# Two-layer conditioned transformer with local, latent and sliding-window attention and gated feed-forward

A Trainium2 kernel in Tile, and a series of changes to it. Each change is traced through the code, then its result is given.

The kernel runs two transformer layers over 512 latent and 256 context tokens, with features on the partitions and tokens on the free axis. TensorE multiplies float32r high and low parts into PSUM, ScalarE and VectorE do the normalisation, softmax and evacuation, and DMAs on the sync queue stream the projection weight panels through `wr`, from which `load_w` or `load_start` makes a high and low pair, in `wh`/`wl` unless another tag is given. Attention is written as Python generators: `attend` interleaves the score half of one job, the weighted half of the job before it, and steps of the FIFO `side_work`, which holds projections and the final scaling of finished pairs. All SBUF tiles come from one pool, each tag with its own slot count, and each PSUM tag has a count in `PBUFS`. Dependencies between accesses produce the semaphores, and a tile waits for a slot until every access to an earlier holder is done.

## The inputs

The reference program's inputs, by name, type and shape:

~~~text
x: float32 [1, 512, 1024]
c: float32 [1, 1024]
ctx: float32 [1, 256, 1024]
c_ctx: float32 [1024]
mod_w: float32 [2, 1024, 6144]
mod_b: float32 [2, 6144]
even_w_in: float32 [1, 1024, 1952]
mla_q_norm: float32 [1, 256]
mla_kv_norm: float32 [1, 128]
mla_w_q_up: float32 [1, 256, 768]
mla_w_uk: float32 [1, 8, 128, 64]
mla_w_uv: float32 [1, 8, 128, 64]
na_rel_bias: float32 [1, 8, 15, 31]
even_w_out: float32 [1, 1024, 1024]
odd_w_in: float32 [1, 1024, 1280]
swa_sinks: float32 [1, 16]
odd_w_out: float32 [1, 1024, 1024]
ffn_w_gate_up: float32 [2, 1024, 5632]
ffn_w_down: float32 [2, 2816, 1024]
final_norm: float32 [1024]
~~~

## The kernel

This version passes the check below.

~~~python
from collections import deque
from contextlib import ExitStack, contextmanager
import numpy as np
import concourse.bass as bass
from concourse import mybir
from concourse._compat import with_exitstack
F32 = mybir.dt.float32
F32R = mybir.dt.float32r
AF = mybir.ActivationFunctionType
ALU = mybir.AluOpType
AX = mybir.AxisListType
P = 128
D = 1024
KT = D // P
NL = 512
NX = 256
NT = NL + NX
GW = 64
CB = 16
NBLK = 4
EPS = 1e-6
BIG = -1e30
NFF = 22
CHUNKS = ((0, 6), (6, 6), (12, 5), (17, 5))
MLA_SCALE = 96.0 ** -0.5
LOWEST = -3.0e38
LATS = slice(0, NL)
CTXS = slice(NL, NT)
BUFS = dict(b=24, part=4, st=12, wr=3, wh=3, wl=3, p=8, ph=4, pl=4, sm=10, nb=2)
PBUFS = dict(s=3, t=2, o=1, d=2)
LAG = 1
EV = "ldr"
WHEN = 1
QF = 1
NR = "nb"
LATER = 300
PE_MODS = ((0, 1), (0, 4))
SCALES = (1, 1, 1, 1, 0, 0, 0, 0)
KEEP = 1
OUTQ = 1
E0, E1, EF = 1, 1, 0
ORDER = ("q", "q01", "q2k", "nm")
COPY = ("vva", "vva", "vva")
L3 = 50
SCHED = dict(schedule_with_timeline_sim=True)
TURN = ("t", "ttd", "ttd")
LOWER = 50
HB = 0
HF = 0
LOE = {(0, 2, 0): None, (0, 2, 1): 1, (0, 5, 0): None, (0, 5, 1): 1, (1, 2, 0): None, (1, 2, 1): None, (1, 5, 0): None, (1, 5, 1): None}
PATTERN = ("fbsfbsfbsfs",) * 3
BG = ((1, 2, 1, 1, 0), 4, (2, 0), (0, 0))
STEPS = ((6, 10, 8, 10), 3, 4)
HALVES = (slice(0, 256), slice(256, 512))
SWAP8 = [(i // 16) * 16 + (i % 16 + 8) % 16 for i in range(32)]
SWAP16 = [(i + 16) % 32 for i in range(32)]
def span(n):
    return max(0, n - 1), min(NBLK, n + 2)
@with_exitstack
def hybrid_kernel(ctx: ExitStack, tc, I, out):
    nc = tc.nc
    sb = ctx.enter_context(tc.tile_pool(name="sb", bufs=1))
    ps = ctx.enter_context(tc.tile_pool(name="ps", bufs=1, space=bass.MemoryType.PSUM))
    dr = ctx.enter_context(tc.tile_pool(name="dr", bufs=1, space=bass.MemoryType.DRAM))
    count = [0]
    def T(tag, shape, dt=F32):
        count[0] += 1
        return sb.tile(shape, dt, tag=tag, name=f"{tag}_{count[0]}", bufs=BUFS.get(tag, 1))
    def B(dt=F32, tag="b"):
        return T(tag, [P, NT], dt)
    def PS(tag):
        count[0] += 1
        return ps.tile([P, 512], F32, tag=tag, name=f"ps{tag}_{count[0]}", bufs=PBUFS[tag])
    ring = [0]
    def PG():
        ring[0] += 1
        return PS("stsdtsd"[ring[0] % 7])
    def dma(o, i):
        return nc.sync.dma_start(f(o), f(i))
    V, S, G, PE = nc.vector, nc.scalar, nc.gpsimd, nc.tensor
    def f(ap):
        return ap.bitcast(F32) if ap.dtype == F32R else ap
    def const(name, shape, dt=F32):
        t = T(name if dt is F32 else "nb", shape, F32)
        dma(t, I[name])
        if dt is F32:
            return t
        r = T(name + "_r", shape, dt)
        S.copy(r, t)
        return r
    cond_col, pick = T("cond_col", [P, KT, 32]), T("pick", [P, 2])
    dma(cond_col, I["cond_col"])
    dma(pick, I["pick"])
    cond = T("cond", [P, 2, D])
    X = [B() for _ in range(KT)]
    for k in range(KT):
        dma(X[k][:, LATS], I["xc"][k, :, LATS])
    modb = const("modb", [P, 96])
    ident_r = const("ident", [P, P], F32R)
    def load_cond():
        for v in range(2):
            dma(cond[:, v, :], I["cond"][v].partition_broadcast(P))
            S.activation(cond[:, v, :], cond[:, v, :], AF.Silu)
    ident = f(ident_r)
    eps = T("eps", [P, 1])
    V.memset(eps, EPS)
    ones = T("ones", [P, P])
    V.memset(ones, 1.0)
    zeros = T("zeros", [P, 1])
    G.memset(zeros, 0.0)
    S.activation(cond_col, cond_col, AF.Silu)
    MOD = {}
    dense = [True]
    def mods_pe(l, comp, get):
        one = float(comp in (1, 4))
        for v in range(2):
            MOD[l, comp, v] = T(f"mod{l}{comp}{v}", [P, 8])
        for c in range(4):
            o = get()
            for k in range(KT):
                if k % 2 == 0:
                    w = T("st", [P, 512]) if comp == 1 else T(("ph", "pl")[k // 2 % 2], [P, 512])
                    dma(w, I["mod_wp"][PE_MODS.index((l, comp)), c, k // 2])
                g = slice(32 * (k % 4), 32 * (k % 4) + 32)
                PE.matmul(o[g, :NX], cond_col[:, k], w[:, NX * (k % 2) : NX * (k % 2) + NX], start=k < 4, stop=k > 3)
            t, d = T("p", [P, NX]), get()
            S.copy(t, o[:, :NX])
            for m in range(2):
                PE.matmul(d[:, 2 * m : 2 * m + 2], t[:, m * P : (m + 1) * P], pick, start=True, stop=True)
            for v in range(2):
                r = MOD[l, comp, v][:, 2 * c : 2 * c + 2]
                at = l * 48 + comp * 8 + 2 * c
                V.scalar_tensor_tensor(r, d[:, :4].rearrange("p (m x) -> p m x", x=2)[:, :, v], one,
                                       modb[:, at : at + 2], op0=ALU.add, op1=ALU.add)
                for m in range(2):
                    MOD[l, comp, v, 2 * c + m] = r[:, m : m + 1]
            yield
    def mod_tile(l, comp, m, vecs):
        at, ts, one = l * 48 + comp * 8 + m, {}, float(comp in (1, 4))
        for v in vecs:
            if m == 0:
                MOD[l, comp, v] = T(f"mod{l}{comp}{v}", [P, 8])
            ts[v] = MOD[l, comp, v][:, m : m + 1]
        if dense[0]:
            rs, ws = [], []
            for i in range(2):
                w, c = T(("ph", "pl")[i], [P, 512]), slice(512 * i, 512 * i + 512)
                dma(w, I["mod_w"][at, :, c])
                if 0 in vecs:
                    junk = T("p", [P, 512], mybir.dt.bfloat16)
                    V.tensor_tensor_reduce(out=junk, in0=w, in1=cond[:, 0, c], op0=ALU.mult, op1=ALU.add, scale=1.0,
                                           scalar=ts[0] if i else 0.0, accum_out=ts[0])
                ws.append(w)
            if 0 in vecs:
                V.scalar_tensor_tensor(ts[0], ts[0], one, modb[:, at : at + 1], op0=ALU.add, op1=ALU.add)
                MOD[l, comp, 0, m] = ts[0]
                yield
            if 1 in vecs:
                for i, w in enumerate(ws):
                    rs.append(T("part", [P, 1]))
                    G.tensor_tensor(w, w, cond[:, 1, 512 * i : 512 * i + 512], op=ALU.mult)
                    S.activation(w, w, AF.Identity, accum_out=rs[i])
                V.tensor_tensor(ts[1], rs[0], rs[1], op=ALU.add)
                V.scalar_tensor_tensor(ts[1], ts[1], one, modb[:, at : at + 1], op0=ALU.add, op1=ALU.add)
                MOD[l, comp, 1, m] = ts[1]
                yield
            return
        w = T("wr", [P, D])
        dma(w, I["mod_w"][at])
        for v, t in ts.items():
            junk = T("pl", [P, D], mybir.dt.bfloat16)
            V.tensor_tensor_reduce(out=junk, in0=w, in1=cond[:, v, :], op0=ALU.mult, op1=ALU.add, scale=1.0, scalar=0.0,
                                   accum_out=t)
            V.scalar_tensor_tensor(t, t, one, modb[:, at : at + 1], op0=ALU.add, op1=ALU.add)
            MOD[l, comp, v, m] = t
            yield
    def component(l, comp):
        if (l, comp) in PE_MODS:
            yield from mods_pe(l, comp, PG if dense[0] else PQ)
            return
        for m in range(KT):
            yield from mod_tile(l, comp, m, (0, 1))
    def all_mods():
        for comp in (2, 4, 3, 5):
            yield from component(0, comp)
        for comp in (1, 0):
            yield from component(1, comp)
        for comp in (2, 4, 3, 5):
            for m in range(KT):
                yield from mod_tile(1, comp, m, (0,))
    mods = all_mods()
    def bg(n=1):
        for _ in range(n):
            next(mods, None)
    def mod(*which):
        while which not in MOD:
            bg()
        return MOD[which]
    def load_w(src, kt, m, eng=None, tag=None):
        r = T("wr", [P, kt * m])
        dma(r, src)
        h, lo = (B(F32R, tag)[:, : kt * m] if tag else T(x, [P, kt * m], F32R) for x in ("wh", "wl"))
        S.copy(h, r)
        (G if eng else V).tensor_tensor(lo, r, f(h), op=ALU.subtract)
        return tuple(x.rearrange("p (k m) -> p k m", k=kt) for x in (h, lo))
    def mm3(outs, w, mov, first=True, last=True):
        wh, wl = w
        n = len(mov)
        for o, c in outs:
            for k, (mh, ml) in enumerate(mov):
                PE.matmul(o, wh[:, k], mh[:, c], start=first and k == 0, stop=False)
                PE.matmul(o, wh[:, k], ml[:, c], start=False, stop=False)
                PE.matmul(o, wl[:, k], mh[:, c], start=False, stop=last and k == n - 1)
    def banks(cols, get, rows=P):
        return [(get()[:rows, : c.stop - c.start], c) for c in cols]
    def PQ():
        return PS("d")
    outs = [0, None]
    def PO():
        if PBUFS["o"] > 1:
            return PS("o")[:, :NX]
        outs[0] += 1
        return outs[1][:, HALVES[outs[0] % 2]]
    def split(src, eng=None, dst=None):
        p, n = src.shape
        h, lo = dst or (B(F32R), B(F32R))
        S.copy(h[:p, :n], src)
        (eng or V).tensor_tensor(lo[:p, :n], src, f(h[:p, :n]), op=ALU.subtract)
        return h, lo
    def square_sum(acc, src, c, tag="p", eng=None):
        n = c.stop - c.start
        t = B(tag=tag)
        S.activation(t[:, :n], src[:, c], AF.Square)
        if acc is None:
            return t
        (eng or V).tensor_tensor(acc[:, :n], acc[:, :n], t[:, :n], op=ALU.add)
        return acc
    def rstd(acc, nfeat, c, r, get=PQ, tag="p"):
        n = c.stop - c.start
        m, d = n // P, get()
        col, diag = T("sm", [P, 6, 2]), B(tag=tag)
        col = col.rearrange("p a b -> p (a b)")[:, :m]
        for i in range(m):
            PE.matmul(d[:, i : i + 1], acc[:, i * P : (i + 1) * P], ones[:, :1], start=True, stop=True)
        S.activation(col, d[:, :m], AF.Sqrt, bias=eps, scale=1.0 / nfeat)
        V.reciprocal(col, col)
        V.tensor_tensor(diag[:, :n].rearrange("p (a b) -> p a b", b=P), ident.unsqueeze(1).to_broadcast([P, m, P]),
                        col.unsqueeze(2).to_broadcast([P, m, P]), op=ALU.mult)
        for i in range(0, n, 512):
            w = min(512, n - i)
            d = get()
            PE.matmul(d[:, :w], ones, diag[:, i : i + w], start=True, stop=True)
            S.copy(r[:, c.start + i : c.start + i + w], d[:, :w])
    def rms(srcs, c, r, get=PQ, tag="p"):
        acc = None
        for s in srcs:
            acc = square_sum(acc, s, c, tag)
        rstd(acc, P * len(srcs), c, r, get, tag)
    def modulate(dst, src, k, r, l, comp, v, c, eng=None):
        t = B(tag="p")
        h, lo = dst
        sc, sh = mod(l, comp + 1, v, k), mod(l, comp, v, k)
        V.scalar_tensor_tensor(t[:, c], src[:, c], sc, r[:, c], op0=ALU.mult, op1=ALU.mult)
        S.activation(h[:, c], t[:, c], AF.Identity, bias=sh, scale=1.0)
        V.scalar_tensor_tensor(lo[:, c], t[:, c], sh, f(h[:, c]), op0=ALU.add, op1=ALU.subtract)
    class Norm:
        def __init__(self, src, use, eng=None):
            self.src, self.use, self.eng, self.acc, self.r = src, use, eng, None, None
        def add(self, k, c):
            self.acc = square_sum(self.acc if k else None, self.src[k], c, eng=self.eng)
        def rest(self, acc, c, v):
            self.r = self.r or B(tag=NR)
            rstd(acc, D, c, self.r, PG)
            yield
            for k in range(KT):
                self.use(k, self.r, c, v)
                yield
    def modulated(src, l, comp, eng=None):
        res = []
        def use(k, r, c, v):
            if k == len(res):
                res.append((B(F32R), B(F32R)))
            modulate(res[k], src[k], k, r, l, comp, v, c, eng)
        return Norm(src, use, eng), res
    def rope(dst, src, tabs, swap, scale=1.0, tag="b", eng=None):
        p = src.shape[0]
        x, y = B(tag=tag), B(tag=tag)
        S.activation(x[:p, LATS], src, AF.Copy, scale=scale)
        V.stream_shuffle(y[:p, LATS], x[:p, LATS], mask=swap)
        eng = eng or G
        eng.tensor_tensor(x[:p, LATS], x[:p, LATS], tabs[:p, 0, :], op=ALU.mult)
        eng.tensor_tensor(y[:p, LATS], y[:p, LATS], tabs[:p, 1, :], op=ALU.mult)
        eng.tensor_tensor(dst, x[:p, LATS], y[:p, LATS], op=ALU.add)
    def finish_pair(po, dn, nq):
        rc, hl = T("sm", [P, 6, 2]), T("sm", [P, 6, 4], F32R)
        h, lo = (hl.rearrange("p q (s x) -> p q s x", x=2)[:, :nq, :, x] for x in range(2))
        V.reciprocal(rc[:, :nq], dn[:, :nq])
        V.tensor_copy(h, rc[:, :nq])
        V.tensor_tensor(lo, rc[:, :nq], f(h), op=ALU.subtract)
        for q0, n in ((0, 4), (4, 2))[: 1 if nq == 4 else 2]:
            c = slice(q0 * P, (q0 + n) * P)
            d = PS("t")
            for i in range(n):
                PE.matmul(d[:4, i * P : (i + 1) * P], hl[:, q0 + i, :], ident_r, start=True, stop=True)
            rows = T("pl", [P, 512], F32R)
            S.copy(rows[:4, : n * P], d[:4, : n * P])
            d = PS("t")
            PE.matmul(d[:, : n * P], sel, rows[:4, : n * P], start=True, stop=True)
            V.tensor_tensor(po[:, c], po[:, c], d[:, : n * P], op=ALU.mult)
    turns, phase = [0], [0]
    def copy(dst, src):
        turns[1:] = [turns[1] + 1] if turns[1:] else [1]
        if COPY[phase[0]][turns[1] % len(COPY[phase[0]])] == "v":
            V.tensor_copy(dst, src)
        else:
            S.copy(dst, src)
    def turned(blocks):
        n = len(blocks) * P
        turns[0] += 1
        o = PS(TURN[phase[0]][turns[0] % len(TURN[phase[0]])])
        for i, b in enumerate(blocks):
            PE.transpose(o[:, i * P : (i + 1) * P], b, ident)
        t = T(("ph", "pl")[turns[0] % 2], [P, 512])
        copy(t[:, :n], o[:, :n])
        return t
    def units_of(blocks, qtiles):
        units, cur = [], []
        for kt in sorted({kt for _, kt in blocks}, key=lambda kt: (kt < 4, kt)):
            qs = [q for q in qtiles if (q, kt) in blocks]
            if len(cur) + len(qs) > 4:
                units.append(cur)
                cur = []
            cur += [(kt, q) for q in qs]
        return units + [cur]
    def weighted(o, lanes):
        us = [units_of(blocks, qs) for _, blocks, qs in lanes]
        for n in range(len(us[0])):
            parts = [turned([blocks[q, kt] for kt, q in us[i][n]]) for i, (_, blocks, _) in enumerate(lanes)]
            at = 0
            while at < len(us[0][n]):
                for i, (v, _, qs) in enumerate(lanes):
                    kt, q = us[i][n][at]
                    w = sum(1 for x in us[i][n] if x[0] == kt)
                    r = slice(64 * i, 64 * i + 64)
                    c = slice((q - qs[0]) * P, (q - qs[0] + w) * P)
                    first, last = (n, at) == (0, 0), n == len(us[i]) - 1 and at + w == len(us[i][n])
                    PE.matmul(o[r, c], v(kt), parts[i][:, at * P : (at + w) * P], start=first, stop=last)
                at += w
            yield
    def exps(p, c, nm, dn):
        S.activation(p[:, c], p[:, c], AF.Exp, bias=nm, scale=-1.0, accum_out=dn)
    def take(p, c, s, bias, start, nm):
        V.tensor_tensor_reduce(out=p[:, c], in0=s, in1=bias, op0=ALU.add, op1=ALU.min, scale=-1.0, scalar=start,
                               accum_out=nm)
    class Head:
        def __init__(self, side, scores, v, reach, bias, start, sums, mins):
            self.side, self.scores, self.v, self.reach, self.bias, self.start = side, scores, v, reach, bias, start
            self.dn = lambda q: sums[:, q, side : side + 1]
            self.mx = lambda q: mins[:, q, side : side + 1]
    def latent_lane(h, qs, blocks):
        sc = PS("s")
        for i, n in enumerate(qs):
            h.scores(sc[:, i * NX : (i + 1) * NX], n, CTXS)
        for i, n in enumerate(qs):
            a, z = h.reach(n)
            w = (z - a) * P
            s = PS("s")[:, :w]
            h.scores(s, n, slice(a * P, z * P))
            p = B(tag="p")
            take(p, slice(w, w + NX), sc[:, i * NX : (i + 1) * NX], zeros.to_broadcast([P, NX]), h.start, h.mx(n))
            take(p, slice(0, w), s, h.bias(n), h.mx(n), h.mx(n))
            exps(p, slice(0, w + NX), h.mx(n), h.dn(n))
            for j, kt in enumerate([*range(a, z), 4, 5]):
                blocks[n, kt] = p[:, j * P : (j + 1) * P]
            yield True
    def context_lane(h, qs, blocks):
        sc, p = PS("s"), B(tag="p")
        for i, n in enumerate(qs):
            c = slice(i * NX, (i + 1) * NX)
            h.scores(sc[:, c], n, CTXS)
            take(p, c, sc[:, c], zeros.to_broadcast([P, NX]), -LOWEST, h.mx(n))
            exps(p, c, h.mx(n), h.dn(n))
            for j in range(2):
                blocks[n, 4 + j] = p[:, i * NX + j * P : i * NX + (j + 1) * P]
        yield True
    def job(lanes, use, then=None):
        all_blocks = [{} for _ in lanes]
        for (h, qs), blocks in zip(lanes, all_blocks):
            yield from (latent_lane if qs[0] < 4 else context_lane)(h, qs, blocks)
        yield False
        o = PO()
        yield from weighted(o, [(h.v, blocks, qs) for (h, qs), blocks in zip(lanes, all_blocks)])
        use(o)
        if then:
            beside(then)
    def pair_jobs(hs, po, ctx_q, then):
        for qs in (((4, 5),) if ctx_q else ()) + ((0, 1), (2, 3)):
            c = slice(qs[0] * P, qs[0] * P + NX)
            yield job([(h, qs) for h in hs], lambda o, c=c: S.copy(po[:, c], o), then if qs[0] == 2 else None)
    def head_jobs(h, po, then):
        r = slice(64 * h.side, 64 * h.side + 64)
        for qs in ((4,), (5,)), ((0, 1), (2, 3)):
            def use(o, qs=qs):
                for i, x in enumerate(qs):
                    c = slice(x[0] * P, (x[-1] + 1) * P)
                    S.copy(po[r, c], o[64 * i : 64 * i + 64, : c.stop - c.start])
            yield job([(h, x) for x in qs], use, then if qs[0][0] == 0 else None)
    @contextmanager
    def shifted(by):
        tc.cur_priority += by
        yield
        tc.cur_priority -= by
    side_work, lower = deque(), [LOWER]
    def step(n=1):
        for _ in range(n):
            while side_work:
                try:
                    with shifted(lower[0]):
                        next(side_work[0])
                    break
                except StopIteration:
                    side_work.popleft()
    def drain(gen=None):
        while side_work and (gen is None or gen in side_work):
            step()
    rate, len_jobs = [(0, 0)], [1]
    def attend(jobs, lag=LAG):
        todo = deque()
        outs[1] = PS("o") if PBUFS["o"] == 1 else None
        for j in jobs:
            n, units = rate[0]
            bg(int(len_jobs[0] * units) - int((len_jobs[0] - 1) * units))
            len_jobs[0] += 1
            pattern = PATTERN[phase[0]]
            sides, back, front = pattern.count("s"), todo.popleft() if len(todo) >= lag else None, True
            i = 0
            for x in pattern:
                if x == "s":
                    step((i + 1) * n // sides - i * n // sides)
                    i += 1
                elif x == "f":
                    front = front and next(j)
                elif back:
                    back = None if next(back, back) is back else back
            while front:
                front = next(j)
            if back:
                for _ in back:
                    pass
            todo.append(j)
        for j in todo:
            for _ in j:
                pass
    def new_q():
        return [T("st", [P, NT], F32R) for _ in range(2)]
    def new_k():
        return [(T("st", [P, NT], F32R), T("st", [P, NT], F32R)) for _ in range(2)]
    def put_q(ts, scale):
        def use(src, c):
            for side, t in enumerate(ts):
                r, x = slice(64 * side, 64 * side + 64), slice(64 - 64 * side, 128 - 64 * side)
                if scale is None:
                    S.copy(t[r, c], src[r])
                    G.tensor_tensor(t[x, c], src[r], f(t[r, c]), op=ALU.subtract)
                    continue
                S.activation(t[r, c], src[r], AF.Copy, scale=scale)
                V.scalar_tensor_tensor(t[x, c], src[r], scale, f(t[r, c]), op0=ALU.mult, op1=ALU.subtract)
        return use
    def put_k(ks):
        def use(src, c):
            for side, (k1, k2) in enumerate(ks):
                r, x = slice(64 * side, 64 * side + 64), slice(64 - 64 * side, 128 - 64 * side)
                S.copy(k1[r, c], src[r])
                S.copy(k1[x, c], src[r])
                V.tensor_tensor(k2[r, c], src[r], f(k1[r, c]), op=ALU.subtract)
                V.tensor_tensor(k2[x, c], src[r], f(k1[r, c]), op=ALU.subtract)
        return use
    def put(t, rows=P, scale=1.0):
        def use(src, c):
            S.activation(t[:rows, c], src, AF.Copy, scale=scale)
        return use
    def stacked_scores(t1, ks):
        def scores(o, q, keys):
            x = t1[:, q * P : (q + 1) * P]
            PE.matmul(o, x, ks[0][:, keys], start=True, stop=False)
            PE.matmul(o, x, ks[1][:, keys], start=False, stop=True)
        return scores
    r = B(tag="nb")
    rms(X, LATS, r, lambda: PS("t"))
    A = [(B(F32R), B(F32R)) for _ in range(KT)]
    def load_start(k):
        w = T("wr", [P, 768])
        dma(w, I["w_start"][k])
        return split(w, dst=(T("wh", [P, 768], F32R), T("wl", [P, 768], F32R)))
    def three(o, a, b, first, last):
        PE.matmul(o, a[0], b[0], start=first, stop=False)
        PE.matmul(o, a[0], b[1], start=False, stop=False)
        PE.matmul(o, a[1], b[0], start=False, stop=last)
    def start_products(k, c, ov, oqk):
        w = load_start(k)
        wv = [x[:, :512] for x in w]
        for i, o in enumerate(ov):
            tok = slice(c.start + i * P, c.start + (i + 1) * P)
            three(o, [x[:, tok] for x in A[k]], wv, k == 0, k == KT - 1)
        for i, o in enumerate(oqk):
            three(o, [x[:, 512 + i * P : 640 + i * P] for x in w], [x[:, c] for x in A[k]], k == 0, k == KT - 1)
    def project(src, use, cols=(LATS, CTXS), m=P, every=2, eng=None, w=None, get=PQ):
        w = w or load_w(src, KT, m, eng)
        for c in cols:
            o, _ = banks([c], get, m)[0]
            for k in range(KT):
                mm3([(o, c)], (w[0][:, k : k + 1], w[1][:, k : k + 1]), A[k : k + 1], k == 0, k == KT - 1)
                if k % every == every - 1:
                    yield
            use(o, c)
    def put_vs(vs, kt, o):
        for p in range(4):
            copy(vs[p][:, kt * P : (kt + 1) * P], o[:, p * P : (p + 1) * P])
    def keys_of(v, side):
        return lambda kt: v[:, kt * P + 64 * side : kt * P + 64 * side + 64]
    ov = [PS("s"), PS("s"), PS("s"), PS("t")]
    oqk = [PS("d"), PS("d")]
    turn = [0]
    def PM():
        turn[0] += 1
        return PS("ot"[turn[0] % 2])
    scales = mods_pe(0, 1, PM)
    for k in range(KT):
        for _ in range(SCALES[k]):
            next(scales)
        if k == 0:
            load_cond()
        shift = mod_tile(0, 0, k, (0, 1))
        next(shift)
        modulate(A[k], X[k], k, r, 0, 0, 0, LATS)
        if WHEN == 0:
            next(shift)
        if WHEN == 3 and k:
            next(last)
        last = shift
        start_products(k, LATS, ov, oqk)
        if WHEN == 1:
            next(shift)
    if WHEN == 3:
        next(last)
    sel = const("sel", [4, P], F32R)
    VN = [B() for _ in range(4)]
    sets = [(new_q(), new_k()) for _ in range(2)]
    put_q(sets[0][0], 0.125)(oqk[0], LATS)
    put_k(sets[0][1])(oqk[1], LATS)
    for t in range(4):
        put_vs(VN, t, ov[t])
    first = [project(I["w_in0"][1], put_q(sets[1][0], 0.125)), project(I["w_in0"][5], put_k(sets[1][1]))]
    for g in first:
        for _ in range(4):
            next(g)
    tc.cur_priority += LATER
    for k in range(KT):
        dma(X[k][:, CTXS], I["xc"][k, :, CTXS])
    rms(X, CTXS, r, lambda: PS("t"))
    for k in range(KT):
        modulate(A[k], X[k], k, r, 0, 0, 1, CTXS)
    tc.cur_priority -= LATER
    ov = [PS("s"), PS("s")]
    oqk = [PS("s")[:, :NX], PS("t")[:, :NX]]
    for k in range(KT):
        start_products(k, CTXS, ov, oqk)
    put_q(sets[0][0], 0.125)(oqk[0], CTXS)
    put_k(sets[0][1])(oqk[1], CTXS)
    for t in range(2):
        put_vs(VN, 4 + t, ov[t])
    def beside(gen):
        side_work.append(gen)
        return gen
    def nb_tiles(h):
        ts = [T("nb", [P, 640]) for _ in range(2)]
        for i in range(2):
            dma(ts[i], I["nb"][h, i])
        cut = (slice(0, 256), slice(256, 640), slice(0, 384), slice(384, 640))
        return lambda n: ts[n // 2][:, cut[n]]
    def put_rope(t, tabs, swap, rows=P, scale=1.0, tag="b", eng=None):
        def use(src, c):
            if c is LATS:
                rope(t[:rows, c], src, tabs, swap, scale, tag, eng)
            else:
                S.activation(t[:rows, c], src, AF.Copy, scale=scale)
        return use
    def gained(groups):
        d, m = PQ(), NT // P
        n = m * len(groups)
        col = T("sm", [P, 6, 2]).rearrange("p a b -> p (a b)")[:, :n]
        for i, (tiles, _) in enumerate(groups):
            acc = None
            for t in tiles:
                s = B()
                S.activation(s, t, AF.Square, scale=(P * len(tiles)) ** -0.5)
                if acc is not None:
                    V.tensor_tensor(s, s, acc, op=ALU.add)
                acc = s
            for j in range(m):
                PE.matmul(d[:, i * m + j : i * m + j + 1], acc[:, j * P : (j + 1) * P], ones[:, :1], start=True, stop=True)
        S.activation(col, d[:, :n], AF.Sqrt, bias=eps)
        V.reciprocal(col, col)
        yield
        for i, (tiles, g0) in enumerate(groups):
            diag, r = B(), B()
            V.tensor_tensor(diag.rearrange("p (a b) -> p a b", b=P), ident.unsqueeze(1).to_broadcast([P, m, P]),
                            col[:, i * m : i * m + m].unsqueeze(2).to_broadcast([P, m, P]), op=ALU.mult)
            for c in (LATS, CTXS):
                d = PQ()
                PE.matmul(d[:, : c.stop - c.start], ones, diag[:, c], start=True, stop=True)
                S.copy(r[:, c], d[:, : c.stop - c.start])
            res = []
            for j, t in enumerate(tiles):
                V.scalar_tensor_tensor(t, t, gains[:, g0 + j : g0 + j + 1], r, op0=ALU.mult, op1=ALU.mult)
                res.append(split(t, V))
            groups[i] = res
            yield
    rope0 = const("rope0", [P, 2, NL])
    gains = const("mla_gain", [P, 3])
    ON, lat_raw, kr = [], [None] * 3, []
    def na_operands(p):
        sets.append((new_q(), new_k()))
        yield from project(I["w_in0"][p], put_q(sets[p][0], 0.125))
        yield from project(I["w_in0"][p + 4], put_k(sets[p][1]))
    def latent_raw(i):
        lat_raw[i] = B()
        yield from project(I["w_in0"][8 + i], put(lat_raw[i]))
    def finish(po, sums, nq):
        finish_pair(po, sums, nq)
        yield
    def cut(w, a, m):
        return w[0][:, :, a : a + m], w[1][:, :, a : a + m]
    def up(w, mov, use):
        for c in (LATS, CTXS):
            o = banks([c], PQ)
            mm3(o, w, mov)
            use(*o[0])
            yield
    VM, KR, QR, KA, QA, ready = [], [], [], [], ([], []), []
    kn, qn, wu = [], [], {}
    ROPE, NOPE, USED = (slice(64, 96), slice(32, 64)), (slice(0, 64), slice(64, 128)), (slice(0, 96), slice(0, 128))
    def latent_key():
        kr.append(B())
        yield from project(I["w_kr"], put_rope(kr[0], rope0, SWAP8, 32, tag="p"), m=32)
    def latent_norms():
        groups = [(lat_raw[2:], 2), (lat_raw[:2], 0)]
        yield from gained(groups)
        wu["ckv"], wu["cq"] = groups
    def mla_prepare():
        wu["kv"] = load_w(I["w_ukv"], 2, 512, G)
        w = load_w(I["w_qr"], 2, 256, G)
        wu["qn"] = load_w(I["w_qn"], 2, 512, G)
        KR.extend(split(kr[0][:32, :NT], V))
        VM.extend(B() for _ in range(4))
        yield
        yield from pair_ups(0)
        for i in range(2):
            t = B()
            yield from up(cut(w, i * P, P), wu["cq"], put_rope(t, rope0, SWAP8, scale=MLA_SCALE, eng=V if "r" in EV and i == 0 else None))
            QR.append(split(t, V))
            if i == 0:
                ready.append(latent_operands(0))
    def pair_ups(p):
        kn.append(B())
        qn.append(B())
        wk = wu["kv"]
        yield from up(cut((wk[0][:, 0:1], wk[1][:, 0:1]), p * P, P), wu["ckv"], put(kn[p]))
        yield from up(cut(wu["qn"], p * P, P), wu["cq"], put(qn[p], scale=MLA_SCALE))
        for t0, n in ((0, 4), (4, 2)):
            o = PQ()
            for i in range(n):
                tok = slice((t0 + i) * P, (t0 + i + 1) * P)
                three(o[:, i * P : (i + 1) * P], [x[:, tok] for x in wu["ckv"][0]],
                      [x[:, 1, p * P : (p + 1) * P] for x in wk], True, True)
            copy(VM[p][:, t0 * P : (t0 + n) * P], o[:, : n * P])
            yield
    def latent_operands(h):
        p, s = divmod(h, 2)
        r, u = NOPE[s], USED[s]
        rr = slice(32 * (h % 4), 32 * (h % 4) + 32)
        if p < 2:
            if p == 0:
                KA.append([T("st", [P, NT], F32R) for _ in range(2)])
            QA[s].append([T("st", [P, NT], F32R) for _ in range(2)])
            for t in [*(KA[s] if p == 0 else ()), *QA[s][p]] if s else ():
                (V if "z" in EV else G).memset(f(t[:32]), 0.0)
            if p == 0:
                for i in range(2):
                    V.tensor_copy(KA[s][i][ROPE[s]], KR[i][:32])
        (ka, kc), (qa, qb) = KA[s], QA[s][p % 2]
        for x, (hi, lo) in ((kn[p], (ka, kc)), (qn[p], (qa, qb))):
            S.copy(hi[r], x[r])
            (V if "l" in EV and p < 1 else G).tensor_tensor(lo[r], x[r], f(hi[r]), op=ALU.subtract)
        for t, x in zip((qa, qb), QR[h // 4]):
            if "d" in EV:
                dma(t[ROPE[s]], x[rr])
            else:
                G.dma_start(t[ROPE[s]], x[rr])
        def scores(o, q, keys):
            q = slice(q * P, (q + 1) * P)
            PE.matmul(o, qa[u, q], ka[u, keys], start=True, stop=False)
            PE.matmul(o, qb[u, q], ka[u, keys], start=False, stop=False)
            PE.matmul(o, qa[u, q], kc[u, keys], start=False, stop=True)
        return scores
    def na_jobs():
        for p in range(4):
            if p == 3:
                lower[0] = L3
            gs = []
            for x in ORDER[p]:
                if x == "q":
                    gs = [beside(g) for g in (first if p == 0 else (na_operands(p + 1),))]
                else:
                    beside(latent_raw(int(x)) if x in "012" else {"k": latent_key, "n": latent_norms, "m": mla_prepare}[x]())
            rate[0] = STEPS[0][p], BG[0][p]
            po = B()
            sums, mins = T("sm", [P, 6, 2]), T("sm", [P, 6, 2])
            hs = []
            for s in range(2):
                t1, ks = sets[p]
                hs.append(Head(s, stacked_scores(t1[s], ks[s]), keys_of(VN[p], s), span, nb_tiles(2 * p + s), -LOWEST, sums, mins))
            yield from pair_jobs(hs, po, True, finish(po, sums, 6))
            for g in gs:
                drain(g)
            ON.append(po)
    dense[0] = False
    attend(na_jobs())
    drain()
    OM, O, ONE, OME = [], [], V, (V, V, V, V)
    def mla_jobs():
        phase[0], lower[0] = 1, LOWER
        rate[0] = STEPS[1], BG[0][4]
        ready.append(latent_operands(1))
        for h in range(8):
            p, s = divmod(h, 2)
            if s == 0:
                g = beside(pair_ups(p + 1)) if p < 3 else None
                po = B()
                sums, mins = T("sm", [P, 6, 2]), T("sm", [P, 6, 2])
            yield from head_jobs(Head(s, ready[h], keys_of(VM[p], s), lambda n: (0, 4), lambda n: zeros.to_broadcast([P, NL]),
                                      -LOWEST, sums, mins), po, finish(po, sums, 6) if s else None)
            if s == 0 and g:
                drain(g)
            if h < 6:
                ready.append(latent_operands(h + 2))
            if h == 6:
                O.extend(split(o, ONE) for o in ON)
            if s == 1:
                OM.append(po)
    attend(mla_jobs())
    drain()
    dense[0] = True
    H = []
    for k in range(KT):
        t = B()
        dma(t, I["xc"][k])
        H.append(t)
    O += [split(o, OME[i], (B(F32R, "st"), B(F32R, "st"))) for i, o in enumerate(OM)]
    def add_residual(m, o, l, comp, v, c, dst=None):
        g = mod(l, comp, v, m)
        if dst is None or v:
            V.scalar_tensor_tensor((dst or H[m])[:, c], o, g, H[m][:, c], op0=ALU.mult, op1=ALU.add)
            return
        d = dst[:, c].rearrange("p (r n c) -> p n r c", n=4, r=8)
        for n in range(NBLK):
            b = slice(n * P, (n + 1) * P)
            V.scalar_tensor_tensor(d[:, n], o[:, b].rearrange("p (r c) -> p r c", r=8), g,
                                   H[m][:, b].rearrange("p (r c) -> p r c", r=8), op0=ALU.mult, op1=ALU.add)
    def output(src, mov, l, comp, streams, norm, units, dst=None, keep=False):
        rest, kept = iter(()), []
        for i, (c, v) in enumerate(streams):
            for m in range(KT):
                w = kept[m] if keep and i else load_w(src(m), len(mov), P, LOE[l, comp, i], "b" if keep else None)
                if keep and i == 0:
                    kept.append(w)
                o = banks([c], PG)
                mm3(o, w, mov)
                add_residual(m, o[0][0], l, comp, v, c, dst and dst[m])
                norm.add(m, c)
                next(rest, None)
                bg(units[i])
            for _ in rest:
                pass
            rest = norm.rest(norm.acc, c, v)
        for _ in rest:
            pass
    STREAMS0 = ((LATS, 0), (CTXS, 1))
    STREAMS1 = ((HALVES[0], 0), (HALVES[1], 0))
    norm, a = modulated(H, 0, 3)
    output(lambda m: I["w_out0"][m], O, 0, 2, STREAMS0, norm, BG[2])
    def ffn(l, a, streams, new, norm):
        wide = [c for c, _ in streams] if l == 0 else [LATS]
        for ci, (k0, kc) in enumerate(CHUNKS):
            hs = []
            for j in range(k0, k0 + kc):
                cols = [c for c, _ in streams] if j < 2 else wide
                s = B(tag="p")
                dst = [B(F32R, "st") for i in range(2)]
                og = banks(cols, PG)
                mm3(og, load_w(I["w_gu"][l, j, 0], KT, P), a)
                for o, c in og:
                    S.activation(s[:, c], o, AF.Silu)
                ou = banks(cols, PG)
                mm3(ou, load_w(I["w_gu"][l, j, 1], KT, P), a)
                for o, c in ou:
                    V.tensor_tensor(s[:, c], s[:, c], o, op=ALU.mult)
                    S.copy(dst[0][:, c], s[:, c])
                    V.tensor_tensor(dst[1][:, c], s[:, c], f(dst[0][:, c]), op=ALU.subtract)
                hs.append(dst)
                bg(BG[1])
            src = lambda m: I["w_dn"][l, m, :, k0 * P : (k0 + kc) * P]
            if ci < len(CHUNKS) - 1:
                for m in range(KT):
                    o = banks(wide, PG)
                    mm3(o, load_w(src(m), kc, P), hs)
                    for i, (x, c) in enumerate(o):
                        add_residual(m, x, l, 5, i, c)
            else:
                while new is not None and len(new) < KT:
                    new.append(B())
                output(src, hs, l, 5, streams, norm, BG[3], new, KEEP and new is None)
    new = []
    norm, A = modulated(new, 1, 0, G if E0 else None)
    ffn(0, a, STREAMS0, new, norm)
    H = new
    parked = []
    for k in range(KT):
        t = dr.tile([P, NL], F32, name=f"parked{k}")
        dma(t, H[k][:, LATS])
        parked.append(t)
    rope1 = T("rope0", [P, 2, NL])
    dma(rope1, I["rope1"])
    mask = T("nb", [P, 384])
    dma(mask, I["swa_mask"])
    sink_bc = const("sink_bc", [P, 16])
    sink_neg = T("sink_neg", [P, 16])
    V.tensor_scalar(sink_neg, sink_bc, -1.0, None, op0=ALU.mult)
    sets = {}
    def swa_queries(p, every=1, get=PQ):
        q, sets[p] = B(), new_q()
        yield from project(I["w_in1"][p], put_rope(q, rope1, SWAP16, scale=0.125), (LATS,), every=every, get=get)
        put_q(sets[p], None)(q[:, LATS], LATS)
    k32, v32, KS = B(), B(), new_k()
    kv = [load_w(I["w_in1"][8 + i], KT, P) for i in range(2)]
    kv_use = put_rope(k32, rope1, SWAP16), put(v32)
    for i in range(2):
        beside(project(None, kv_use[i], (LATS,), w=kv[i], get=PG))
    if QF:
        beside(swa_queries(0, get=PG))
    drain()
    for i in range(2):
        beside(project(None, kv_use[i], (CTXS,), w=kv[i], get=PG))
    for p in range(QF, 2):
        beside(swa_queries(p, get=PG))
    drain()
    put_k(KS)(k32, slice(0, NT))
    VS = B()
    for t0, n in ((0, 4), (4, 2)):
        o = PS("t")
        for i in range(n):
            PE.transpose(o[:, i * P : (i + 1) * P], v32[:, (t0 + i) * P : (t0 + i + 1) * P], ident)
        copy(VS[:, t0 * P : (t0 + n) * P], o[:, : n * P])
    def swa_bias(n):
        a, z = span(n)
        return mask[:, (a - n + 1) * P : (z - n + 1) * P]
    OS, O = [], []
    def swa_finish(p, po, sums, mins):
        extra = T("sm", [P, 4, 2])
        for s in range(2):
            S.activation(extra[:, :, s], mins[:, :4, s], AF.Exp, bias=sink_bc[:, 2 * p + s : 2 * p + s + 1], scale=1.0)
        V.tensor_tensor(sums[:, :4], sums[:, :4], extra, op=ALU.add)
        finish_pair(po, sums, 4)
        yield
    def swa_jobs():
        for p in range(8):
            kv = p // 4
            g = beside(swa_queries(p + 2)) if p < 6 else None
            po = B()
            sums, mins = T("sm", [P, 6, 2]), T("sm", [P, 6, 2])
            hs = [Head(s, stacked_scores(sets[p][s], KS[kv]), keys_of(VS, kv), span, swa_bias,
                       sink_neg[:, 2 * p + s : 2 * p + s + 1], sums, mins) for s in range(2)]
            yield from pair_jobs(hs, po, False, swa_finish(p, po, sums, mins))
            if g:
                drain(g)
            OS.append(po)
    phase[0] = 2
    rate[0] = STEPS[2], 0
    attend(swa_jobs())
    drain()
    H = []
    for k in range(KT):
        t = B()
        dma(t[:, LATS], parked[k])
        H.append(t)
    O = [split(o[:, LATS], dst=(B(F32R, "st"), B(F32R))) for o in OS]
    norm, a = modulated(H, 1, 3, G if E1 else None)
    output(lambda m: I["w_out1"][m], O, 1, 2, STREAMS1, norm, (0, 0))
    def finished(m, r, c, v):
        o = B(tag="p")
        V.scalar_tensor_tensor(o[:, c], H[m][:, c], fn[:, m : m + 1], r[:, c], op0=ALU.mult, op1=ALU.mult)
        (nc.sync, nc.scalar)[m % 2 if OUTQ else 0].dma_start(out[m, :, c], o[:, c])
    fn = const("final_norm", [P, 8])
    ffn(1, a, STREAMS1, None, Norm(H, finished, G if EF else None))
def _panels(w, m=P):
    k, n = w.shape
    return np.ascontiguousarray(w.reshape(k // P, P, n // m, m).transpose(2, 1, 0, 3)).reshape(n // m, P, -1)
def _rope_table(pos, half, rep):
    inv = (np.float32(10000.0) ** (-np.arange(0, half, 2, dtype=np.float32) / np.float32(half))).astype(np.float32)
    rows = []
    for x in pos:
        ang = inv[:, None] * x.astype(np.float32)[None, :]
        c, s = np.cos(ang), np.sin(ang)
        rows.append(np.stack([np.concatenate([c, c]), np.concatenate([-s, s])], axis=1))
    return np.ascontiguousarray(np.tile(np.concatenate(rows), (rep, 1, 1)).astype(np.float32))
def _arrange(a):
    t = np.arange(NL)
    n, rr, cc = t // 128, (t // CB) % 8, t % CB
    perm = rr * GW + n * CB + cc
    r = {}
    xc = np.concatenate([a["x"][0][perm], a["ctx"][0]], axis=0)
    r["xc"] = xc.T.reshape(KT, P, NT)
    r["cond"] = np.concatenate([a["c"], a["c_ctx"][None]], axis=0)
    r["cond_col"] = np.pad(r["cond"].reshape(2, KT, P).transpose(2, 1, 0), ((0, 0), (0, 0), (0, 30)))
    w = [a["mod_w"][l, :, c * D : c * D + D].reshape(4, 2, P, 4, NX).transpose(3, 0, 2, 1, 4) for l, c in PE_MODS]
    r["mod_wp"] = np.stack(w).reshape(-1, 4, 4, P, 512)
    r["pick"] = np.arange(P)[:, None] % 32 == np.arange(2)
    r["mod_w"] = a["mod_w"].transpose(0, 2, 1).reshape(96, P, D)
    r["modb"] = a["mod_b"].reshape(96, P).T
    w = a["even_w_in"][0]
    mla, na = w[:, :416], w[:, 416:]
    r["w_in0"] = _panels(np.concatenate([na[:, :1024], mla[:, :384]], axis=1))
    r["w_kr"] = _panels(mla[:, 384:], 32)[0]
    r["w_start"] = np.concatenate([na[:, 1024:], na[:, :128], na[:, 512:640]], axis=1).reshape(KT, P, 768)
    qu = a["mla_w_q_up"][0].reshape(256, 8, 96)
    r["w_qn"] = _panels(qu[:, :, :64].reshape(256, 512), 512)[0]
    r["w_qr"] = _panels(qu[:, :, 64:].reshape(256, 256), 256)[0]
    uk = a["mla_w_uk"][0].transpose(1, 0, 2).reshape(P, 512)
    uv = a["mla_w_uv"][0].transpose(1, 0, 2).reshape(P, 512)
    r["w_ukv"] = np.concatenate([uk, uv], axis=1)
    r["mla_gain"] = np.concatenate([a["mla_q_norm"][0].reshape(2, P), a["mla_kv_norm"]], axis=0).T
    r["rope0"] = _rope_table((perm // GW, perm % GW), 16, 4)
    r["rope1"] = _rope_table((t // GW, t % GW), 32, 2)
    bias = np.pad(a["na_rel_bias"][0], ((0, 0), (0, 0), (0, 1)), constant_values=BIG)
    u = np.arange(P)
    ur, uc = u // CB, u % CB
    tiles = []
    for qb in range(NBLK):
        for kb in range(*span(qb)):
            qc, kc = qb * CB + uc[:, None], kb * CB + uc[None, :]
            start = np.clip(qc - 8, 0, GW - 16)
            ok = (kc >= start) & (kc < start + 16)
            tiles.append(bias[:, ur[None, :] - ur[:, None] + 7, np.where(ok, kc - qc + 15, 31)])
    r["nb"] = np.concatenate(tiles, axis=2).reshape(8, P, 2, 640).transpose(0, 2, 1, 3)
    r["w_out0"] = _panels(np.concatenate([a["even_w_out"][0][512:], a["even_w_out"][0][:512]], axis=0))
    gu = a["ffn_w_gate_up"].reshape(2, KT, P, 2, NFF, P)
    r["w_gu"] = gu.transpose(0, 4, 3, 2, 1, 5).reshape(2, NFF, 2, P, 1024)
    dn = a["ffn_w_down"].reshape(2, NFF, P, KT, P)
    r["w_dn"] = dn.transpose(0, 3, 2, 1, 4).reshape(2, KT, P, NFF * P)
    r["w_in1"] = _panels(a["odd_w_in"][0])
    r["w_out1"] = _panels(a["odd_w_out"][0])
    s = a["swa_sinks"][0]
    r["sink_bc"] = np.tile(s[None], (P, 1))
    d = u[:, None] - u[None, :]
    prev, nxt = np.where(d <= 0, 0, BIG), np.where(d >= 0, 0, BIG)
    r["swa_mask"] = np.concatenate([prev, 0 * d, nxt], axis=1)
    r["final_norm"] = a["final_norm"].reshape(8, P).T
    r["ident"] = np.eye(P)
    r["sel"] = (np.arange(4)[:, None] // 2 == u[None, :] // 64).astype(np.float32)
    return {k: np.ascontiguousarray(x, dtype=np.float32) for k, x in r.items()}
_INS = ['x', 'c', 'ctx', 'c_ctx', 'mod_w', 'mod_b', 'even_w_in', 'mla_q_norm', 'mla_kv_norm', 'mla_w_q_up',
        'mla_w_uk', 'mla_w_uv', 'na_rel_bias', 'even_w_out', 'odd_w_in', 'swa_sinks', 'odd_w_out',
        'ffn_w_gate_up', 'ffn_w_down', 'final_norm']
_OUTS = [((1, 512, 1024), 'float32')]
def kernel(**inputs):
    import numpy as _np
    import concourse.bacc as _bacc
    import concourse.tile as _tile
    from concourse import mybir as _mybir
    from concourse.bass_utils import run_bass_kernel_spmd as _run
    nc = _bacc.Bacc("TRN2", target_bir_lowering=False, num_devices=1)
    arrays, args = {}, {}
    for name, a in _arrange({n: _np.asarray(inputs[n]) for n in _INS}).items():
        arrays[f"in_{name}_dram"] = a
        args[name] = nc.dram_tensor(f"in_{name}_dram", a.shape, _mybir.dt.from_np(a.dtype), kind="ExternalInput").ap()
    out = nc.dram_tensor("out_0_dram", (KT, P, NL), F32, kind="ExternalOutput").ap()
    with _tile.TileContext(nc, **SCHED) as tc:
        hybrid_kernel(tc, args, out)
    r = _run(nc, [arrays], core_ids=[0])
    got = r.results[0]["out_0_dram"].reshape(D, NL)
    return _np.ascontiguousarray(got.T)[None]
~~~

## The check

Each version is built for the chip and then run in the instruction-level simulator with its race detector on. The run must end, and the outputs must be finite and agree with the reference within bounds. A version can fail by a data race (a PSUM bank conflict among them), a semaphore race, a deadlock, NaN or inf, wrong values, a read of memory that it has not written, or a refusal by the build. The simulator fills memory that was never written with NaN and refuses most reads of bytes that still belong to an earlier tile. Tile gives a tile its slot at its first write; tiles of one tag take their slots in the order in which the code first writes them, while other ready work may be reordered; a deadlock over slots is found when the kernel is built.

## Change 1, to the kernel above

This one passes the check and is taken as given; some later changes start from it.

~~~diff
--- before.py
+++ after.py
@@ -31,7 +31,7 @@
 LAG = 1
 EV = "ldr"
 WHEN = 1
-QF = 1
+QF, Q1, SW0 = 1, 1, 10
 NR = "nb"
 LATER = 300
 PE_MODS = ((0, 1), (0, 4))
@@ -42,7 +42,7 @@
 ORDER = ("q", "q01", "q2k", "nm")
 COPY = ("vva", "vva", "vva")
 L3 = 50
-SCHED = dict(schedule_with_timeline_sim=True)
+SCHED = dict(schedule_with_timeline_sim=True, auto_bufs=True)
 TURN = ("t", "ttd", "ttd")
 LOWER = 50
 HB = 0
@@ -59,13 +59,13 @@
 @with_exitstack
 def hybrid_kernel(ctx: ExitStack, tc, I, out):
     nc = tc.nc
-    sb = ctx.enter_context(tc.tile_pool(name="sb", bufs=1))
+    sb = ctx.enter_context(tc.tile_pool(name="sb"))
     ps = ctx.enter_context(tc.tile_pool(name="ps", bufs=1, space=bass.MemoryType.PSUM))
     dr = ctx.enter_context(tc.tile_pool(name="dr", bufs=1, space=bass.MemoryType.DRAM))
     count = [0]
     def T(tag, shape, dt=F32):
         count[0] += 1
-        return sb.tile(shape, dt, tag=tag, name=f"{tag}_{count[0]}", bufs=BUFS.get(tag, 1))
+        return sb.tile(shape, dt, tag=tag, name=f"{tag}_{count[0]}", bufs=None if tag in ('wr', 'wh', 'wl', 'ph', 'pl') else BUFS.get(tag, 1))
     def B(dt=F32, tag="b"):
         return T(tag, [P, NT], dt)
     def PS(tag):
@@ -851,7 +851,7 @@
     drain()
     for i in range(2):
         beside(project(None, kv_use[i], (CTXS,), w=kv[i], get=PG))
-    for p in range(QF, 2):
+    for p in range(QF, Q1):
         beside(swa_queries(p, get=PG))
     drain()
     put_k(KS)(k32, slice(0, NT))
@@ -875,13 +875,14 @@
     def swa_jobs():
         for p in range(8):
             kv = p // 4
-            g = beside(swa_queries(p + 2)) if p < 6 else None
+            rate[0] = STEPS[2] if p else SW0, 0
+            gs = [beside(swa_queries(q)) for q in range(Q1 if p == 0 else p + 2, min(p + 3, 8))]
             po = B()
             sums, mins = T("sm", [P, 6, 2]), T("sm", [P, 6, 2])
             hs = [Head(s, stacked_scores(sets[p][s], KS[kv]), keys_of(VS, kv), span, swa_bias,
                        sink_neg[:, 2 * p + s : 2 * p + s + 1], sums, mins) for s in range(2)]
             yield from pair_jobs(hs, po, False, swa_finish(p, po, sums, mins))
-            if g:
+            for g in gs:
                 drain(g)
             OS.append(po)
     phase[0] = 2
~~~

## Change 2, on top of change 1

~~~diff
--- before.py
+++ after.py
@@ -27,6 +27,7 @@
 LATS = slice(0, NL)
 CTXS = slice(NL, NT)
 BUFS = dict(b=24, part=4, st=12, wr=3, wh=3, wl=3, p=8, ph=4, pl=4, sm=10, nb=2)
+SIZES = dict(b=3072, st=3072, p=3072, nb=3072, wr=4096, wh=4096, wl=4096, ph=2048, pl=2048, sm=96)
 PBUFS = dict(s=3, t=2, o=1, d=2)
 LAG = 1
 EV = "ldr"
@@ -42,7 +43,7 @@
 ORDER = ("q", "q01", "q2k", "nm")
 COPY = ("vva", "vva", "vva")
 L3 = 50
-SCHED = dict(schedule_with_timeline_sim=True, auto_bufs=True)
+SCHED = dict(schedule_with_timeline_sim=True)
 TURN = ("t", "ttd", "ttd")
 LOWER = 50
 HB = 0
@@ -59,13 +60,20 @@
 @with_exitstack
 def hybrid_kernel(ctx: ExitStack, tc, I, out):
     nc = tc.nc
-    sb = ctx.enter_context(tc.tile_pool(name="sb"))
+    sb = ctx.enter_context(tc.tile_pool(name="sb", bufs=1))
     ps = ctx.enter_context(tc.tile_pool(name="ps", bufs=1, space=bass.MemoryType.PSUM))
     dr = ctx.enter_context(tc.tile_pool(name="dr", bufs=1, space=bass.MemoryType.DRAM))
     count = [0]
     def T(tag, shape, dt=F32):
         count[0] += 1
-        return sb.tile(shape, dt, tag=tag, name=f"{tag}_{count[0]}", bufs=None if tag in ('wr', 'wh', 'wl', 'ph', 'pl') else BUFS.get(tag, 1))
+        if tag not in SIZES:
+            return sb.tile(shape, dt, tag=tag, name=f"{tag}_{count[0]}", bufs=1)
+        n = int(np.prod(shape[1:]))
+        t = sb.tile([P, SIZES[tag] // (2 if dt == mybir.dt.bfloat16 else 4)], dt, tag=tag, name=f"{tag}_{count[0]}",
+                    bufs=BUFS[tag])[: shape[0], :n]
+        if len(shape) == 3:
+            t = t.rearrange("p (a b) -> p a b", a=shape[1])
+        return t
     def B(dt=F32, tag="b"):
         return T(tag, [P, NT], dt)
     def PS(tag):
~~~

The change removes `auto_bufs`, allocates each tag in `SIZES` at one fixed size and returns a sliced view, and gives every other tag `bufs=1`. Two things are to be checked: whether each tag outside `SIZES`, `part` included, never needs two live tiles, and whether the views from `T` keep the shape and dtype that callers rearrange and bitcast.

`BUFS` holds `part=4`, but `T` now passes `bufs=1` for each tag that `SIZES` does not list. The constants and the `mod{l}{comp}{v}` tags are allocated once each, and `rope0` had one slot already. With `dense[0]` set, `mod_tile` appends `rs[0]` and `rs[1]`, both of tag `part`, and reads the two in `V.tensor_tensor(ts[1], rs[0], rs[1], op=ALU.add)`. So `part` needs two live tiles and has one slot.

The views are harmless: each is cut to `shape`, keeps `dt`, and regains its third axis by `rearrange`, so `f` and the callers see what they saw.

The circle forms in the first `mod_tile(0, 0, k, (0, 1))`. `S.activation(w, w, AF.Identity, accum_out=rs[i])` with i = 0 takes 1 of 1 slots. With i = 1 it waits for `rs[0]` to be released. That release follows the add, and the add reads `rs[1]`, which is still unwritten. `MOD[0, 0, 1, 0]` is never produced, and the context `modulate` that reads it stops with everything behind it.

Verdict: it deadlocks.

Result: the version deadlocked.

~~~text
DeadlockException: Deadlock detected!
Tile pl_127_444 (needed by I-445, InstDMACopy from kernel.py::87) is waiting for a slot of tag 'pl' of pool 'sb' (bufs=4); all of that tag's slots are held by pl_100_330, pl_117_399, pl_66_192, pl_83_261.
Tile rope0_2015_10164 (needed by I-10165, InstDMACopy from kernel.py::87) is waiting for a slot of tag 'rope0' of pool 'sb' (bufs=1); all of that tag's slots are held by rope0_239_972.
Tile part_73_228 (needed by I-230, InstActivation from kernel.py::170) is waiting for a slot of tag 'part' of pool 'sb' (bufs=1); all of that tag's slots are held by part_72_225.
Tile ph_135_485 (needed by I-486, InstDMACopy from kernel.py::87) is waiting for a slot of tag 'ph' of pool 'sb' (bufs=4); all of that tag's slots are held by ph_115_395, ph_125_440, ph_81_257, ph_98_326.
[cut]
~~~

## Change 3, on top of change 1

This one passes the check and is taken as given; a later change starts from it.

~~~diff
--- before.py
+++ after.py
@@ -42,7 +42,7 @@
 ORDER = ("q", "q01", "q2k", "nm")
 COPY = ("vva", "vva", "vva")
 L3 = 50
-SCHED = dict(schedule_with_timeline_sim=True, auto_bufs=True)
+SCHED = dict(schedule_with_timeline_sim=True)
 TURN = ("t", "ttd", "ttd")
 LOWER = 50
 HB = 0
@@ -59,13 +59,13 @@
 @with_exitstack
 def hybrid_kernel(ctx: ExitStack, tc, I, out):
     nc = tc.nc
-    sb = ctx.enter_context(tc.tile_pool(name="sb"))
+    sb = ctx.enter_context(tc.tile_pool(name="sb", bufs=1))
     ps = ctx.enter_context(tc.tile_pool(name="ps", bufs=1, space=bass.MemoryType.PSUM))
     dr = ctx.enter_context(tc.tile_pool(name="dr", bufs=1, space=bass.MemoryType.DRAM))
     count = [0]
     def T(tag, shape, dt=F32):
         count[0] += 1
-        return sb.tile(shape, dt, tag=tag, name=f"{tag}_{count[0]}", bufs=None if tag in ('wr', 'wh', 'wl', 'ph', 'pl') else BUFS.get(tag, 1))
+        return sb.tile(shape, dt, tag=tag, name=f"{tag}_{count[0]}", bufs=BUFS.get(tag, 1))
     def B(dt=F32, tag="b"):
         return T(tag, [P, NT], dt)
     def PS(tag):
~~~

## Change 4, on top of change 1

~~~diff
--- before.py
+++ after.py
@@ -27,11 +27,13 @@
 LATS = slice(0, NL)
 CTXS = slice(NL, NT)
 BUFS = dict(b=24, part=4, st=12, wr=3, wh=3, wl=3, p=8, ph=4, pl=4, sm=10, nb=2)
+SIZES = dict(b=3072, st=3072, p=3072, nb=3072, wr=4096, wh=4096, wl=4096, ph=2048, pl=2048, sm=96)
 PBUFS = dict(s=3, t=2, o=1, d=2)
 LAG = 1
 EV = "ldr"
 WHEN = 1
-QF, Q1, SW0 = 1, 1, 10
+QF = 1
+LQ, EACH = 50, 0
 NR = "nb"
 LATER = 300
 PE_MODS = ((0, 1), (0, 4))
@@ -42,6 +44,7 @@
 ORDER = ("q", "q01", "q2k", "nm")
 COPY = ("vva", "vva", "vva")
 L3 = 50
+FREE = ()
 SCHED = dict(schedule_with_timeline_sim=True, auto_bufs=True)
 TURN = ("t", "ttd", "ttd")
 LOWER = 50
@@ -50,7 +53,7 @@
 LOE = {(0, 2, 0): None, (0, 2, 1): 1, (0, 5, 0): None, (0, 5, 1): 1, (1, 2, 0): None, (1, 2, 1): None, (1, 5, 0): None, (1, 5, 1): None}
 PATTERN = ("fbsfbsfbsfs",) * 3
 BG = ((1, 2, 1, 1, 0), 4, (2, 0), (0, 0))
-STEPS = ((6, 10, 8, 10), 3, 4)
+STEPS = ((6, 10, 8, 10), 3, 3)
 HALVES = (slice(0, 256), slice(256, 512))
 SWAP8 = [(i // 16) * 16 + (i % 16 + 8) % 16 for i in range(32)]
 SWAP16 = [(i + 16) % 32 for i in range(32)]
@@ -65,7 +68,14 @@
     count = [0]
     def T(tag, shape, dt=F32):
         count[0] += 1
-        return sb.tile(shape, dt, tag=tag, name=f"{tag}_{count[0]}", bufs=None if tag in ('wr', 'wh', 'wl', 'ph', 'pl') else BUFS.get(tag, 1))
+        if tag not in SIZES:
+            return sb.tile(shape, dt, tag=tag, name=f"{tag}_{count[0]}", bufs=BUFS.get(tag, 1))
+        n = int(np.prod(shape[1:]))
+        t = sb.tile([P, SIZES[tag] // (2 if dt == mybir.dt.bfloat16 else 4)], dt, tag=tag, name=f"{tag}_{count[0]}",
+                    bufs=None if tag in FREE else BUFS[tag])[: shape[0], :n]
+        if len(shape) == 3:
+            t = t.rearrange("p (a b) -> p a b", a=shape[1])
+        return t
     def B(dt=F32, tag="b"):
         return T(tag, [P, NT], dt)
     def PS(tag):
@@ -851,8 +861,6 @@
     drain()
     for i in range(2):
         beside(project(None, kv_use[i], (CTXS,), w=kv[i], get=PG))
-    for p in range(QF, Q1):
-        beside(swa_queries(p, get=PG))
     drain()
     put_k(KS)(k32, slice(0, NT))
     VS = B()
@@ -875,17 +883,21 @@
     def swa_jobs():
         for p in range(8):
             kv = p // 4
-            rate[0] = STEPS[2] if p else SW0, 0
-            gs = [beside(swa_queries(q)) for q in range(Q1 if p == 0 else p + 2, min(p + 3, 8))]
             po = B()
             sums, mins = T("sm", [P, 6, 2]), T("sm", [P, 6, 2])
             hs = [Head(s, stacked_scores(sets[p][s], KS[kv]), keys_of(VS, kv), span, swa_bias,
                        sink_neg[:, 2 * p + s : 2 * p + s + 1], sums, mins) for s in range(2)]
             yield from pair_jobs(hs, po, False, swa_finish(p, po, sums, mins))
-            for g in gs:
-                drain(g)
             OS.append(po)
     phase[0] = 2
+    lower[0] = LQ
+    for p in range(QF, 8):
+        beside(swa_queries(p))
+        if EACH:
+            drain()
+            lower[0] += EACH
+    drain()
+    lower[0] = LOWER
     rate[0] = STEPS[2], 0
     attend(swa_jobs())
     drain()
~~~

The change issues `swa_queries` for pairs 1 to 7 and drains them before `swa_jobs` starts, and allocates tags in `SIZES` as views of fixed-size tiles. Two things are to be checked: whether the `st` tiles of later `sets` can get slots from earlier pairs whose readers are issued afterwards, and whether the `b` slots suffice for `A`, `VS`, the waiting `q` tiles and `po`.

Tag `st` is first written as `sets[0]`, `KS`, then `sets[1]` onward, so `sets[3]` makes 2 + 4 + 6 = 12. `sets[4]` waits for the score matmuls of pair 0, which the code issues later. Those write tag `s`, which the queued queries do not use since they take `PQ`. The two jobs of a pair fill 2 * 2 * 2 = 8 `p` tiles, exactly `p=8`, so every score of pair 0 can be scheduled with no transpose. `sets[0]` is then released and `sets[4]` is written.

On `b`, `A` holds 16 slots and `VS` one. With the `q` tiles of pairs 4, 5 and 6 waiting, the `rope` of pair 7 adds `x`, `y` and `q`: 17 + 3 + 3 = 23 of 24. All projections therefore leave their `d` tiles and the last reader of `A` runs, freeing 16. The `d` tiles of `turned` can follow, `p` drains, and each pair's scores release the `sets` that the next waiting pair needs. Eight `po`, `VS` and four waiting `q` tiles make 13.

Verdict: it passes the check.

Result: the version passed the check.

## Change 5, on top of change 1

~~~diff
--- before.py
+++ after.py
@@ -882,7 +882,7 @@
             hs = [Head(s, stacked_scores(sets[p][s], KS[kv]), keys_of(VS, kv), span, swa_bias,
                        sink_neg[:, 2 * p + s : 2 * p + s + 1], sums, mins) for s in range(2)]
             yield from pair_jobs(hs, po, False, swa_finish(p, po, sums, mins))
-            for g in gs:
+            if g:
                 drain(g)
             OS.append(po)
     phase[0] = 2
~~~

The change replaces the loop `for g in gs:` at the end of each pass of `swa_jobs` with `if g:` ahead of `drain(g)`. Two things are to be checked: whether the name `g` is bound when `swa_jobs` reads it, and whether `put_q` has written every `sets[p]` by the time pair `p` uses it, given the steps that `attend` takes.

`for g in gs:` made `g` a local of `swa_jobs`. Without it nothing in `swa_jobs` assigns `g`, so the name resolves to `hybrid_kernel`, where `for g in first:` left it at `first[1]`. That generator object is true, so `drain(g)` is called. It loops only while `gen in side_work`, and `first[1]` was drained and popped in `na_jobs`, so the call returns at once. The name is bound and nothing is drained.

`swa_queries` yields 8 times, and its ninth resumption runs `put_q`; a step that ends one generator also advances the next. Pass 0 takes two jobs of 10 steps, and pairs 1 and 2 end by step 17. Later passes take 2 * 4 = 8 steps, with one `swa_finish` between queries. Pair 3 ends at step 1 of pass 2, pair 4 at step 2 of pass 3, pair 5 at step 3 of pass 4, pair 6 at step 4 of pass 5 and pair 7 at step 5 of pass 6. Each is written one pass before its scores read it.

Verdict: it passes the check.

Result: the version passed the check.

## Change 6, on top of change 5

~~~diff
--- before.py
+++ after.py
@@ -27,6 +27,7 @@
 LATS = slice(0, NL)
 CTXS = slice(NL, NT)
 BUFS = dict(b=24, part=4, st=12, wr=3, wh=3, wl=3, p=8, ph=4, pl=4, sm=10, nb=2)
+SIZES = dict(b=3072, st=3072, p=3072, nb=3072, wr=4096, wh=4096, wl=4096, ph=2048, pl=2048, sm=96)
 PBUFS = dict(s=3, t=2, o=1, d=2)
 LAG = 1
 EV = "ldr"
@@ -42,7 +43,7 @@
 ORDER = ("q", "q01", "q2k", "nm")
 COPY = ("vva", "vva", "vva")
 L3 = 50
-SCHED = dict(schedule_with_timeline_sim=True, auto_bufs=True)
+SCHED = dict(auto_bufs=True)
 TURN = ("t", "ttd", "ttd")
 LOWER = 50
 HB = 0
@@ -59,13 +60,20 @@
 @with_exitstack
 def hybrid_kernel(ctx: ExitStack, tc, I, out):
     nc = tc.nc
-    sb = ctx.enter_context(tc.tile_pool(name="sb"))
+    sb = ctx.enter_context(tc.tile_pool(name="sb", bufs=1))
     ps = ctx.enter_context(tc.tile_pool(name="ps", bufs=1, space=bass.MemoryType.PSUM))
     dr = ctx.enter_context(tc.tile_pool(name="dr", bufs=1, space=bass.MemoryType.DRAM))
     count = [0]
     def T(tag, shape, dt=F32):
         count[0] += 1
-        return sb.tile(shape, dt, tag=tag, name=f"{tag}_{count[0]}", bufs=None if tag in ('wr', 'wh', 'wl', 'ph', 'pl') else BUFS.get(tag, 1))
+        if tag not in SIZES:
+            return sb.tile(shape, dt, tag=tag, name=f"{tag}_{count[0]}", bufs=BUFS.get(tag, 1))
+        n = int(np.prod(shape[1:]))
+        t = sb.tile([P, SIZES[tag] // (2 if dt == mybir.dt.bfloat16 else 4)], dt, tag=tag, name=f"{tag}_{count[0]}",
+                    bufs=BUFS[tag])[: shape[0], :n]
+        if len(shape) == 3:
+            t = t.rearrange("p (a b) -> p a b", a=shape[1])
+        return t
     def B(dt=F32, tag="b"):
         return T(tag, [P, NT], dt)
     def PS(tag):
~~~

The change drops `schedule_with_timeline_sim`, restores the pool's `bufs=1`, and makes `T` return views of fixed-size tiles with `BUFS` counts for the tags in `SIZES`. Two things are to be checked: whether the `BUFS` counts admit a schedule free of slot deadlocks without the timeline simulation, and whether each entry of `SIZES` holds the largest tile requested under its tag.

Slots of a tag are granted in the order in which the code first writes its tiles, and `schedule_with_timeline_sim` does not set that order; without it only other ready work moves. `b`, `st`, `p`, `sm`, `nb` and `part` keep their counts, so the five tags that now take 3 or 4 are the ones to count. For `wh` and `wl`, `first` holds two pairs beside one of `load_start`, `mla_prepare` holds three, and `kv` holds two beside `swa_queries(0)`: three of three. A `wr` panel of `load_w` is read out by the two instructions after its DMA, and `mod_tile` without `dense[0]` holds one more across a yield, within three. `mod_tile` and `turned` each keep one `ph` and one `pl`, below four. The counts admit a schedule.

The largest requests are 1024 float32 for `wr`, `wh` and `wl` (4096 bytes), 512 float32 or 1024 bfloat16 for `ph` and `pl` (2048), 768 float32 for `b`, `st`, `p` and `nb` (3072), and 6 * 4 float32 for `sm` (96). `SIZES` equals each, so every view lies inside its tile.

Verdict: it passes the check.

Result: the version passed the check.

## Change 7, on top of change 3

~~~diff
--- before.py
+++ after.py
@@ -27,6 +27,7 @@
 LATS = slice(0, NL)
 CTXS = slice(NL, NT)
 BUFS = dict(b=24, part=4, st=12, wr=3, wh=3, wl=3, p=8, ph=4, pl=4, sm=10, nb=2)
+SIZES = dict(b=3072, st=3072, p=3072, nb=3072, wr=4096, wh=4096, wl=4096, ph=2048, pl=2048, sm=96)
 PBUFS = dict(s=3, t=2, o=1, d=2)
 LAG = 1
 EV = "ldr"
@@ -65,7 +66,14 @@
     count = [0]
     def T(tag, shape, dt=F32):
         count[0] += 1
-        return sb.tile(shape, dt, tag=tag, name=f"{tag}_{count[0]}", bufs=BUFS.get(tag, 1))
+        if tag not in SIZES:
+            return sb.tile(shape, dt, tag=tag, name=f"{tag}_{count[0]}", bufs=BUFS.get(tag, 1))
+        n = int(np.prod(shape[1:]))
+        t = sb.tile([P, SIZES[tag] // (2 if dt == mybir.dt.bfloat16 else 4)], dt, tag=tag, name=f"{tag}_{count[0]}",
+                    bufs=BUFS[tag])[: shape[0], :n]
+        if len(shape) == 3:
+            t = t.rearrange("p (a b) -> p a b", a=shape[1])
+        return t
     def B(dt=F32, tag="b"):
         return T(tag, [P, NT], dt)
     def PS(tag):
~~~

The change makes `T` allocate every tile of a tag in `SIZES` at one fixed size per partition and return a view cut to the requested shape. Two things are to be checked: whether each entry of `SIZES` is at least the largest request under its tag and all entries fit in SBUF, and whether callers' `rearrange` and `bitcast` calls accept the returned views.

The largest requests per tag are `[P, NT]` for `b`, `st`, `p` and `nb`, 768 * 4 = 3072 bytes; `[P, D]` for `wr` and 8 * 128 columns for `wh` and `wl`, 4096; `[P, 512]` float32 or `[P, D]` bfloat16 for `ph` and `pl`, 2048; and `[P, 6, 4]` for `sm`, 96. `SIZES` states these figures, and a slot was already sized to the largest tile of its tag. The sum is 46 * 3072 + 9 * 4096 + 8 * 2048 + 10 * 96 = 195,520 bytes. `cond`, `rope0`, `cond_col` and the small tags add under 17,000. The Trainium skill's page "SBUF — State Buffer" leaves about 208 KiB, 212,992 bytes, so it fits.

The view keeps `dt`, so `f` still turns float32r into float32 at the same width. Two-dimensional views run contiguously from column 0, which `"p (k m) -> p k m"` and `"p (a b) -> p a b"` accept. Of the tags in `SIZES`, only `sm` is requested with three axes, and `T` rebuilds them, so `"p a b -> p (a b)"` and `"p q (s x) -> p q s x"` match. `BUFS` still sets every count.

Verdict: it passes the check.

Result: the version passed the check.
